# A change to a kernel

A Trainium2 kernel in raw Bass. Each change is traced through the code before it is run; then its result is given, and at the end why.

## The inputs

From the reference program:

~~~python
D_MODEL = 1024
BATCH = 1
SEQ = 512
DEPTH = 1
DEC_BATCH = 1
DEC_SEQ = 64
PAST_LEN = 128
CHUNK = 64
H_M = 4
HD_M = 128
D_M = H_M * HD_M
CONV_W = 4
H_FOX = 8
HD_FOX = 64
D_FOX = H_FOX * HD_FOX
FOX_BLOCK = 128
H_MEM = 4
HD_MEM = 128
D_MEM = H_MEM * HD_MEM
N_MEM = 256
N_BRANCH = 3
SPLIT_SIZES = (D_M, D_M, D_M, D_M, H_M, H_M, D_FOX, D_FOX, D_FOX, H_FOX, D_MEM, N_BRANCH * D_MODEL)
N_IN = 4 * D_M + 2 * H_M + 3 * D_FOX + H_FOX + D_MEM + N_BRANCH * D_MODEL
PEER_HEADS = 8
PEER_DQ = 256
N_KEYS = 128
N_EXPERTS = N_KEYS * N_KEYS
PEER_TOPK = 16
PEER_BLOCK = 256
EPS = 1e-6
kernel_name = 'hybrid_mlstm_fox_peer_stream'
~~~

The reference program's inputs, by name, type and shape:

~~~text
x_prompt: float32 [1, 512, 1024]
x_sample: float32 [1, 64, 1024]
mem_prompt: float32 [1, 256, 1024]
cache_fox_k: float32 [1, 1, 128, 8, 64]
cache_fox_v: float32 [1, 1, 128, 8, 64]
cache_fox_lf: float32 [1, 1, 128, 8]
state_mlstm_c: float32 [1, 1, 4, 128, 128]
state_mlstm_n: float32 [1, 1, 4, 128]
state_mlstm_m: float32 [1, 1, 4]
state_conv: float32 [1, 1, 3, 1024]
cache_mem_k: float32 [1, 1, 256, 4, 128]
cache_mem_v: float32 [1, 1, 256, 4, 128]
norm_mix: float32 [1, 1024]
w_in: float32 [1, 1024, 7184]
conv_w: float32 [1, 4, 1024]
conv_b: float32 [1, 1024]
b_m_i: float32 [1, 4]
b_m_f: float32 [1, 4]
norm_m_head: float32 [1, 512]
b_fox_f: float32 [1, 8]
norm_mem: float32 [1, 1024]
w_mem_kv: float32 [1, 1024, 1024]
w_up_m: float32 [1, 512, 1024]
w_up_f: float32 [1, 512, 1024]
w_up_c: float32 [1, 512, 1024]
w_out: float32 [1, 1024, 1024]
norm_ffn: float32 [1, 1024]
peer_wq: float32 [1, 1024, 2048]
peer_keys: float32 [1, 8, 2, 128, 128]
peer_u: float32 [1, 16384, 1024]
peer_v: float32 [1, 16384, 1024]
norm_final: float32 [1024]
~~~

## The kernel

This version passes the check below. Parts that the changes do not touch are left out, as marked.

~~~python
from contextlib import ExitStack
import concourse.bass as bass
from concourse import mybir
F32 = mybir.dt.float32
BF16 = mybir.dt.bfloat16
U32 = mybir.dt.uint32
ALU = mybir.AluOpType
ACT = mybir.ActivationFunctionType
AX = mybir.AxisListType
P = 128
D = 1024
KT = D // P
TP, TS = 512, 64
T = TP + TS
HALF = T // 2
NTT = 5
NMEM = 256
PAST = 128
HM, HF, HC = 4, 8, 4
FD = 64
NB = 3
EPS = 1e-6
NPH = 8
NKEY = 128
TOPK = 16
NHC = NPH * 2
NCH = 128
GRP = 4
NG = NCH // GRP
SQRT_HM = 128 ** -0.5
N_T, N_SMALL, N_MEMK, N_MEMV, N_MV, N_FV = 8, 1, 4, 4, 4, 4
U_T = 0
U_SMALL = U_T + N_T
U_MEMK = U_SMALL + N_SMALL
U_MEMV = U_MEMK + N_MEMK
U_MV = U_MEMV + N_MEMV
U_FV = U_MV + N_MV
U_FILL = U_FV + N_FV
N_JP = 4
N_PROJ, N_GATE = 16, N_JP * 2 * NB
U_MERGE = U_FILL + N_PROJ + N_GATE
U_OUT = U_MERGE + N_JP * NB
U_WQ = U_OUT + KT
U_PEER = U_WQ + NHC
U_V = U_PEER + NCH
RAW, RING = 4, 8
MQ, MK, FQ, FK, CQ, MO = 0, 4, 8, 12, 16, 20
FILL_SLOTS = [MO + k for k in range(4)] + [FQ + k for k in range(12)]
PRE_TILES = 4
PIECE = 8
H_PIECES = (N_PROJ - PRE_TILES) * 6 // HM
GATE_SLOTS = 8
C_MIX, C_FFN, C_FIN, C_MEM, C_HEAD, C_CW, C_CB, C_ZB, C_IB = 0, 8, 16, 24, 32, 36, 68, 76, 77
N_PAR = 78
TBLK = 96
NBLK = T // TBLK
GT = 4
BODY = RING
J_G = 6
G_BODY = 2 * BODY
J_END = J_G + T // GT // G_BODY
PIECES = 8
N_TK = 21
N_MD, N_MA = 9, 8
def attention_items():
    items = [("fox", 2 * hp + hh, qi) for hp in range(HF // 2) for qi in range(NTT) for hh in range(2)]
    return items + [("mem", h, qi) for h in range(HC) for qi in range(NTT)]
def out_slot(kind, h):
    return h // 2 if kind == "fox" else 4 + h
def columns(kind, qi):
    if kind == "mem":
        return NMEM
    return (qi + 1) * P if qi < 4 else PAST + TS
def scale_of(kind):
    return FD ** -0.5 if kind == "fox" else 128 ** -0.5
def out_index(i):
    nf = HF * NTT
    return i // 2 if i < nf else nf // 2 + i - nf
def norms_before(t):
    if t < PRE_TILES:
        return 0
    if t >= N_PROJ:
        return HM
    h, first = (t - PRE_TILES) // 3, (t - PRE_TILES) % 3 == 0
    return max(h - 1, 0) if first else h
def fill_index(x):
    return x + 2 * norms_before(x // 2)
def norm_index(h):
    return 2 * (PRE_TILES + 3 * (h + 1) + 1 + h) if h < HM - 1 else 2 * (N_PROJ + HM - 1)
def gate_pieces(i):
    n, total = (HF + HC) * NTT, 6 * N_GATE
    return range(6 * N_PROJ + total * i // n, 6 * N_PROJ + total * (i + 1) // n)
def gate_halves(i):
    return [p // 3 for p in gate_pieces(i) if p % 3 == 2]
def acc_slot(j):
    return CQ + j % 4
def merged_count(j):
    return 4 * (j // 2) + 3 + j % 2
def program(nc, a, o):
    ctx = ExitStack()
    with ctx:
        BASE = (nc.sbuf_base + 63) // 64 * 64
        used = [BASE]
        def place(name, offset, shape, dt):
            return nc.alloc_sbuf_tensor_at(name, shape, dt, offset=offset)
        def sb(name, shape, dt):
            size = 2 if dt == BF16 else 4
            n = size
            for x in shape[1:]:
                n *= x
            t = place(name, used[0], shape, dt)
            used[0] += (n + 31) // 32 * 32
            return t
        def sem(name):
            return ctx.enter_context(nc.semaphore(name))
        ps = ctx.enter_context(nc.psum_tensor("ps", [P, 8, 512], F32))
# ... lines 117 to 131 left out
        ARENA = used[0]
# ... lines 133 to 136 left out
        mem_sq = place("mem_sq", ARENA + 8 * T * 4 + 8192, [P, KT, NMEM], F32)
        mem_h = place("mem_h", ARENA + 8 * T * 4 + 8192, [P, KT, NMEM], F32)
        mix_h = place("mix_h", ARENA + 8 * T * 4 + 16384, [P, KT, T], F32)
        used[0] = ARENA + 24 * T * 4
        V0 = used[0]
        mv = sb("mv", [P, NTT, 512], F32)
        fv = sb("fv", [P, NTT, 512], F32)
        qz = place("qz", V0, [P, 2, 2, T], F32)
        mg_hi = place("mg_hi", V0, [P, KT, T], BF16)
        mg_lo = place("mg_lo", V0 + KT * T * 2, [P, KT, T], BF16)
        mem_hi = place("mem_hi", V0, [P, KT, NMEM], BF16)
        mem_lo = place("mem_lo", V0 + 4096, [P, KT, NMEM], BF16)
        mkT = sb("mkT", [P, HC, NMEM], F32)
        mvN = sb("mvN", [P, 2, 512], F32)
# ... lines 151 to 153 left out
        vpast = sb("vpast", [P, 512], F32)
        W0 = used[0]
        wk = sb("wk", [P, 5, T], F32)
        R0 = used[0]
        lsig = sb("lsig", [40, T], F32)
        m_row = sb("m_row", [4, T], F32)
# ... lines 160 to 162 left out
        cS = sb("cS", [P, NTT, HM], F32)
        stage = place("stage", R0, [P, 2, T], F32)
        zrow = place("zrow", W0, [40, T], F32)
        trow = place("trow", W0 + 2304, [40, T], F32)
        st = sb("st", [P, 2, 4], F32)
        sm = sb("sm", [P, 2, TS], F32)
# ... lines 169 to 172 left out
        m0 = sb("m0", [4, 1], F32)
        xs = place("xs", W0 + 2 * T * 4, [P, KT, 3 + TS], F32)
        assert used[0] <= nc.sbuf_usable_end, used[0] - nc.sbuf_usable_end
        S = place("S", ARENA, [P, NTT, NHC, NKEY], F32)
        keys = place("keys", ARENA + 40960, [P, NHC, NKEY], F32)
        qr = place("qr", ARENA + 49152, [P, 2, T], F32)
        used[0] = ARENA + 40960
        sA = sb("sA", [P, NHC, NKEY], F32)
        sB = sb("sB", [P, NHC, NKEY], F32)
# ... lines 182 to 188 left out
        ab = sb("ab", [P, 2, NPH, TOPK], U32)
        abf = sb("abf", [P, 2, NPH, TOPK], F32)
        trip = sb("trip", [P, 3, NTT, P], F32)
        gs = sb("gs", [P, 2, NTT * NPH], F32)
        w16 = sb("w16", [P, T], BF16)
        eq = sA[:, :, :].rearrange("p a (k c) -> p (a k) c", c=TOPK)
        gsb = place("gsb", ARENA, [P, 2, P, TBLK], F32)
        assert used[0] <= ARENA + 2 * P * TBLK * 4
        used[0] = ARENA + 2 * P * TBLK * 4
        pair = sb("pair", [P, 4, T], F32)
        hot_hi = sb("hot_hi", [P, 2, GT, P], BF16)
        hot_lo = sb("hot_lo", [P, 2, GT, P], BF16)
        hot2 = sb("hot2", [P, 2, GT, P], BF16)
        hb = sb("hb", [P, 2, T], F32)
        tcol = causal[:, 0:2 * 4 * GT].rearrange("p (a c u) -> p a c u", a=2, c=4)
        assert used[0] <= nc.sbuf_usable_end, used[0] - nc.sbuf_usable_end
        used[0] = ARENA
        W_hi = sb("W_hi", [P, 2, GRP, T], BF16)
        W_lo = sb("W_lo", [P, 2, GRP, T], BF16)
        Gb = sb("Gb", [P, 2, NBLK, GRP, TBLK], F32)
        Hb = sb("Hb", [P, 2, GRP, T], F32)
        wb = sb("wb", [P, 2, T], F32)
        fin_sq = sb("fin_sq", [P, KT, T], F32)
        fin_y = sb("fin_y", [P, KT, T], F32)
        gd = nc.dram_tensor("gd", (NBLK, P, NCH, TBLK), F32, kind="Internal").ap()
        hd = nc.dram_tensor("hd", (NCH, P, T), F32, kind="Internal").ap()
        gz = nc.dram_tensor("gz", (N_GATE, P, T), F32, kind="Internal").ap()
        raw_loaded = [sem(f"raw_loaded{i}") for i in range(RAW)]
        hi_ready, lo_ready, unit_used = sem("hi_ready"), sem("lo_ready"), sem("unit_used")
        mem_in, x_in, par_in, small_in, cw_in = sem("mem_in"), [sem("x_in0"), sem("x_in1")], sem("par_in"), sem("small_in"), sem("cw_in")
        keys_in = sem("keys_in")
        consts, filled = sem("consts"), sem("filled")
        n_sq, n_ssq, n_rms, n_inv = sem("n_sq"), sem("n_ssq"), sem("n_rms"), sem("n_inv")
        n_scaled, n_hi, n_lo = sem("n_scaled"), sem("n_hi"), sem("n_lo")
        t_evac, nat_evac, memk_evac = sem("t_evac"), sem("nat_evac"), sem("memk_evac")
        row_dve, row_act, c_turned, cS_ready = sem("row_dve"), sem("row_act"), sem("c_turned"), sem("cS_ready")
        xs_ready, conv_step, conv_y, conv_done = sem("xs_ready"), sem("conv_step"), sem("conv_y"), sem("conv_done")
        early_out, late_out, conv_out = sem("early_out"), sem("late_out"), sem("conv_out")
        m_bc, m_s, m_arg, m_exp, m_mask = sem("m_bc"), sem("m_s"), sem("m_arg"), sem("m_exp"), sem("m_mask")
        m_sw, m_acc, m_act, m_dve, m_ssq = sem("m_sw"), sem("m_acc"), sem("m_act"), sem("m_dve"), sem("m_ssq")
        m_kt, m_st = sem("m_kt"), sem("m_st")
        nb_sq, nb_hi, nb_dve, mo_sig = sem("nb_sq"), sem("nb_hi"), sem("nb_dve"), sem("mo_sig")
        q_apart, cum_zero = sem("q_apart"), sem("cum_zero")
        a_sc, a_max, a_neg, a_exp = sem("a_sc"), sem("a_max"), sem("a_neg"), sem("a_exp")
        a_rcp, a_norm, a_tr, a_pt = sem("a_rcp"), sem("a_norm"), sem("a_tr"), sem("a_pt")
        a_pv, a_oh, a_ol = sem("a_pv"), sem("a_oh"), sem("a_ol")
        g_ready, g_sig, g_prod, g_acc, g_mhi, g_mlo = (
            sem("g_ready"), sem("g_sig"), sem("g_prod"), sem("g_acc"), sem("g_mhi"), sem("g_mlo"))
        fill_half, fill_evac = sem("fill_half"), sem("fill_evac")
        gate_out = [sem("gate_out0"), sem("gate_out1")]
        gate_in = [sem(f"gate_in{i}") for i in range(GATE_SLOTS)]
        x2_ready = sem("x2_ready")
        q_evac, s_ready, s_evac = sem("q_evac"), sem("s_ready"), sem("s_evac")
        tk, tk_exp, tk_turned, soft, paired = sem("tk"), sem("tk_exp"), sem("tk_turned"), sem("soft"), sem("paired")
        b_col, b_hot, b_prod, b_evac, b_written = (
            sem("b_col"), sem("b_hot"), sem("b_prod"), sem("b_evac"), [sem("b_written0"), sem("b_written1")])
        h_written = [sem("h_written0"), sem("h_written1")]
        gh_in = [sem("gh_in0"), sem("gh_in1")]
        gelu_done, w_mul, w_hi_done, w_lo_done = sem("gelu_done"), sem("w_mul"), sem("w_hi_done"), sem("w_lo_done")
        v_ready, acc_done = sem("v_ready"), sem("acc_done")
        y_out = sem("y_out")
        items = attention_items()
        block = ctx.enter_context(nc.Block())
        @block.sync
        def _(sp):
            def load(src, slot, first, need):
                if not first:
                    sp.wait_ge(lo_ready, need)
                sp.dma_start(raw[:, slot, :], src).then_inc(raw_loaded[slot], 16)
            sp.wait_ge(x_in[0], 16)
            for n in range(RAW):
                load(a["units"][n], n, True, 0)
            with sp.Fori(1, U_PEER // RAW) as i:
                for k in range(RAW):
                    load(a["units"][i * RAW + k], k, False, i * RAW + k - RAW + 1)
            for n in range(U_PEER // RAW * RAW, U_PEER):
                load(a["units"][n], n % RAW, False, n - RAW + 1)
            with sp.Fori(0, NCH // RAW) as i:
                for k in range(RAW):
                    load(a["u_units"][i * RAW + k], (U_PEER + k) % RAW, False, i * RAW + (U_PEER + k - RAW + 1))
            for k in range(GRP):
                load(a["v_units"][k], (U_V + k) % RAW, False, U_V + k - RAW + 1)
            def load_gh(g, pg, need):
                if need is not None:
                    sp.wait_ge(w_mul, need)
                sp.dma_start(Gb[:, pg, :, :, :].rearrange("e b c t -> e b (c t)"),
                             gd[:, :, bass.ds(g * GRP, GRP), :].rearrange("b e c t -> e b (c t)")).then_inc(gh_in[pg], 16)
                sp.dma_start(Hb[:, pg, :, :], hd[bass.ds(g * GRP, GRP)].rearrange("c e t -> e c t")).then_inc(gh_in[pg], 16)
            def load_group(g, pg):
                load_gh(g, pg, (g - 1) * GRP)
                for k in range(GRP):
                    load(a["v_units"][g * GRP + k], (U_V + k) % RAW, False, g * GRP + (U_V + k - RAW + 1))
            for b in range(2):
                sp.wait_ge(b_written[b], NBLK // 2 * PIECES * 16)
                sp.wait_ge(h_written[b], 8 * (NCH - 2 * GRP))
            load_gh(0, 0, None)
            for k in range(GRP, 2 * GRP):
                load(a["v_units"][k], (U_V + k) % RAW, False, U_V + k - RAW + 1)
            load_gh(1, 1, None)
            with sp.Fori(0, (NG - 4) // 2) as i:
                for b in range(2):
                    load_group(i * 2 + 2 + b, b)
            for b in range(2):
                sp.wait_ge(h_written[b], 8 * NCH)
            for g in range(NG - 2, NG):
                load_group(g, g % 2)
            for k in range(0, KT, 2):
                sp.wait_ge(n_scaled, 3 * KT + k + 2)
                sp.dma_start(o["y"][:, k:k + 2, :], fin_y[:, k:k + 2, :]).then_inc(y_out, 16)
            sp.wait_ge(y_out, KT // 2 * 16)
        @block.gpsimd
        def _(pool):
            pool.memset(ones[:, :], 1.0).then_inc(consts, 1)
            pool.memset(ident[:, :], 0.0).then_inc(filled, 1)
            pool.memset(identb[:, :], 0.0).then_inc(filled, 1)
            pool.memset(causal[:, :], 1.0).then_inc(filled, 1)
            pool.memset(maskneg[:, :], 0.0).then_inc(filled, 1)
            pool.memset(epsb[:, :], EPS).then_inc(consts, 1)
            pool.memset(oneb[:, :], 1.0).then_inc(consts, 1)
            pool.memset(cum[:, :], 0.0).then_inc(cum_zero, 1)
            pool.iota(iota[:, :], [[1, P]], base=0, channel_multiplier=0,
# ... lines 310 to 318 left out
            def low_half(n, k):
                pool.wait_ge(hi_ready, n + 1)
                pool.tensor_tensor(w_lo[:, k % RING, :], raw[:, k % RAW, :], w_hi[:, k % RING, :],
                                   ALU.subtract).then_inc(lo_ready, 1)
# ... lines 323 to 331 left out
        def _(act):
            for half in range(2):
                rows = slice(half * KT // 2, (half + 1) * KT // 2)
                act.dma_start(xT[:, rows, :], a["xT"][:, rows, :]).then_inc(x_in[half], 16)
            act.dma_start(par[:, :], a["par"]).then_inc(par_in, 16)
            def load_small():
                act.wait_ge(cum_zero, 1)
                act.dma_start(cum[32:40, TP:TP + PAST], a["lf_past"]).then_inc(small_in, 16)
                act.dma_start(c0[:, :, :], a["c0"]).then_inc(small_in, 16)
                act.dma_start(n0[:, :], a["n0"]).then_inc(small_in, 16)
                act.dma_start(m0[:, :], a["m0"].rearrange("a h -> h a")).then_inc(small_in, 16)
                act.dma_start(m0b[:, :], a["m0"].broadcast_to((P, HM))).then_inc(small_in, 16)
                act.dma_start(kc[:, :, :], a["kc"]).then_inc(small_in, 16)
                act.dma_start(vc[:, :, :], a["vc"]).then_inc(small_in, 16)
                act.dma_start(kpast[:, :, :], a["kpast"]).then_inc(small_in, 16)
                act.dma_start(vpast[:, :], a["vpast"]).then_inc(small_in, 16)
            def square(x, sq, ready=None):
                for k in range(KT):
                    if ready:
                        act.wait_ge(*ready(k))
                    act.activation(sq[:, k, :], x[:, k, :], ACT.Square).then_inc(n_sq, 1)
            def root(i, out, sums):
                act.wait_ge(n_ssq, i + 1)
                act.activation(out, sums, ACT.Sqrt, bias=epsb[:, 0:1], scale=1.0 / D).then_inc(n_rms, 1)
            def high(i, h, hi):
                for k in range(KT):
                    act.wait_ge(n_scaled, KT * i + k + 1)
                    act.activation(hi[:, k, :], h[:, k, :], ACT.Copy).then_inc(n_hi, 1)
            def high_half(n, k, load_count=None):
                act.wait_ge(raw_loaded[k % RAW], load_count)
                act.activation(w_hi[:, k % RING, :], raw[:, k % RAW, :], ACT.Copy).then_inc(hi_ready, 1)
            def high_unit(n):
                if n >= RING:
                    act.wait_ge(unit_used, n - RING + 1)
                high_half(n, n, 16 * (n // RAW + 1))
            act.wait_ge(consts, 8)
# ... lines 368 to 388 left out
            def silu(c):
                act.wait_ge(conv_y, c + 1)
                act.activation(proj[:, c, :], wk[:, 3 + c % 2, :], ACT.Silu).then_inc(conv_done, 1)
            for q in range(N_MEMK):
                act.wait_ge(unit_used, U_MEMK + q + 1)
                act.activation(mkT[:, q, :], ps[:, 2 + q % 2, 0:NMEM], ACT.Copy).then_inc(memk_evac, 1)
                high_unit(U_MEMK + q + RING)
# ... lines 396 to 407 left out
            for first, buf, convs in ((U_MV, mv, (3, 4)), (U_FV, fv, (5, 6, 7))):
# ... lines 409 to 412 left out
                act.activation(buf[:, 0:4, :], ps[:, 4:8, :], ACT.Copy).then_inc(nat_evac, 1)
                act.activation(buf[0:TS, 4, :], ps[0:TS, 2 if buf is mv else 3, :], ACT.Copy).then_inc(nat_evac, 1)
            act.wait_ge(nat_evac, 5)
            act.dma_start(o["fv_p"], fv[:, 0:4, :]).then_inc(early_out, 16)
            act.dma_start(o["fv_s"], fv[0:TS, 4, :]).then_inc(early_out, 16)
            def fill_out(x):
                t, half = x // 2, x % 2
                if half:
                    act.wait_ge(unit_used, U_FILL + t + 1)
                else:
                    act.wait_ge(fill_half, t + 1)
# ... lines 424 to 427 left out
                else:
# ... lines 429 to 431 left out
                    if g >= 2 and not half:
                        act.wait_ge(gate_out[g % 2], g // 2 * 16)
                act.activation(dst, ps[:, 6 + half, 0:HALF], ACT.Copy).then_inc(fill_evac, 1)
                if half:
                    if g >= 0:
# ... lines 437 to 454 left out
            def head_square(h):
                act.wait_ge(m_dve, N_MD * h + 7)
                if h:
                    act.wait_ge(nb_dve, 4 * (h - 1) + 2)
                act.activation(wk[:, 4, :], proj[:, MK + h, :], ACT.Square).then_inc(nb_sq, 1)
            def head_roots(h):
                for half in range(2):
                    act.wait_ge(m_ssq, 2 * h + half + 1)
                    act.activation(wk[:, 4, half * HALF:(half + 1) * HALF], ps[:, 6 + half, 0:HALF], ACT.Sqrt,
                                   bias=epsb[:, 0:1], scale=1.0 / P).then_inc(fill_evac, 1)
            def head_high(h):
                act.wait_ge(nb_dve, 4 * h + 3)
                act.activation(proj_b[:, MO + h, 0, :], proj[:, MK + h, :], ACT.Copy).then_inc(nb_hi, 1)
# ... lines 468 to 525 left out
            def out_high(i):
                kind, h, qi = items[i]
                if kind == "fox" and h % 2 == 0:
                    return
                slot, n = out_slot(kind, h), P if qi < 4 else TS
                if i == 1:
                    act.wait_ge(late_out, 6 * 16)
                act.wait_ge(a_pv, i + 1)
                act.activation(proj_b[:, slot, 0, qi * P:qi * P + n], ps[:, 4 + out_index(i) % 2, 0:n],
                               ACT.Copy).then_inc(a_oh, 1)
            def load_gate(r):
                act.dma_start(proj[:, FQ + r % GATE_SLOTS, :], gz[r]).then_inc(gate_in[r % GATE_SLOTS], 16)
# ... lines 538 to 570 left out
            def merged_high(j):
                act.wait_ge(g_acc, merged_count(j))
                act.activation(mg_hi[:, j, :], proj[:, acc_slot(j), :], ACT.Copy).then_inc(g_mhi, 1)
            for r in range(N_GATE):
                gate = proj[:, FQ + r % GATE_SLOTS, :]
# ... lines 576 to 590 left out
            for n in range(U_OUT, U_WQ):
                high_unit(n + RING)
            square(xT, proj[:, 0:KT, :], lambda k: (x2_ready, k + 1))
            act.dma_start(keys[:, :, :], a["keysT"]).then_inc(keys_in, 16)
            root(2, wk[:, 1, :].rearrange("p (a b) -> p a b", a=2), ps[:, 4:6, 0:HALF])
            high(2, proj[:, 8:8 + KT, :], act_hi)
            for q in range(NHC):
                n = U_WQ + q
                act.wait_ge(unit_used, n + 1)
                if q >= 2:
                    act.wait_ge(s_ready, q - 1)
                act.activation(qr[:, q % 2, :].rearrange("p (a b) -> p a b", a=2),
                               ps[:, 2 * (q % 2):2 * (q % 2) + 2, 0:HALF], ACT.Copy).then_inc(q_evac, 1)
                high_unit(n + RING)
            def chunk(j, k, first=False):
                c = j * BODY + k
                act.wait_ge(unit_used, j * BODY + (U_PEER + k + 1))
                if not (first and k < 2):
                    act.wait_ge(h_written[k % 2], j * (16 * BODY // 2) + 16 * (k // 2))
                act.activation(hb[:, k % 2, :].rearrange("p (a b) -> p a b", a=2),
                               ps[:, 2 * (k % 2):2 * (k % 2) + 2, 0:HALF], ACT.Gelu_apprx_tanh).then_inc(gelu_done, 1)
                high_half(None, U_PEER + k, j * 32 + 16 * ((U_PEER + RING + k) // RAW + 1))
                act.wait_ge(gelu_done, j * BODY + (k + 1))
                act.dma_start(hd[bass.ds(c, 1)].rearrange("c e t -> e (c t)"), hb[:, k % 2, :]).then_inc(h_written[k % 2], 16)
            def write_piece(blk, b, piece, evacuated):
                rows = slice(piece * (NCH // PIECES), (piece + 1) * (NCH // PIECES))
                act.wait_ge(b_evac, evacuated)
                act.dma_start(gd[bass.ds(blk, 1), :, rows, :].rearrange("o e c t -> (o e) (c t)"),
                              gsb[:, b, rows, :].rearrange("e c t -> e (c t)")).then_inc(b_written[b], 16)
            steps = TBLK // GT
            def three_bodies(it, first=False):
                for jj in range(3):
                    for k in range(BODY):
                        chunk(it * 3 + (J_G + jj), k)
                        at_chunk = jj * BODY + k
                        for e in range(2):
                            s = 2 * at_chunk + e
                            b, at = s // steps, (s % steps) * GT
                            act.wait_ge(b_prod, it * (2 * steps) + s + 1)
                            if at == 0 and b == 0 and not first:
                                act.wait_ge(b_written[0], it * (PIECES * 16))
                            if at == 0 and b == 1 and not first:
                                act.wait_ge(b_written[1], it * (PIECES * 16))
                            act.activation(gsb[:, b, :, at:at + GT].rearrange("p k u -> p u k"),
                                           ps[:, 4 + e, :].rearrange("p (u k) -> p u k", u=GT), ACT.Copy).then_inc(b_evac, 1)
                        if at_chunk < PIECES and not first:
                            write_piece(it * 2 - 1, 1, at_chunk, it * (2 * steps))
                        if steps // 2 <= at_chunk < steps // 2 + PIECES:
                            write_piece(it * 2, 0, at_chunk - steps // 2, it * (2 * steps) + steps)
            for k in range(BODY):
                chunk(0, k, first=True)
            with act.Fori(1, J_G) as j:
                for k in range(BODY):
                    chunk(j, k)
            act.wait_ge(tk, NTT * N_TK)
            act.activation(trip[:, 2, :, :], trip[:, 2, :, :], ACT.Exp).then_inc(tk_exp, 1)
            act.wait_ge(paired, 1)
            three_bodies(0, first=True)
            with act.Fori(1, NBLK // 2) as it:
                three_bodies(it)
            for k in range(BODY):
                if k < 4:
                    for piece in range(k * PIECES // 4, (k + 1) * PIECES // 4):
                        write_piece(NBLK - 1, 1, piece, T // GT)
                chunk(J_END, k)
            def second(g, b, more):
                if g is not None:
                    act.wait_ge(unit_used, g * GRP + (U_V - GRP))
                for k in range(GRP):
                    act.wait_ge(w_mul, (0 if g is None else g * GRP) + k + 1)
                    act.activation(W_hi[:, b, k, :], wb[:, k % 2, :], ACT.Copy).then_inc(w_hi_done, 1)
                if more:
                    for k in range(GRP):
                        act.wait_ge(unit_used, g * GRP + (U_V - GRP + k + 1))
                        high_half(None, U_V + (0 if b else GRP) + k, loads(g, k))
            def loads(g, k):
                return g * 16 + 16 * ((U_V + GRP + k) // RAW + 1)
            second(None, 0, False)
            with act.Fori(0, (NG - 2) // 2) as i:
                for b in range(2):
                    second(i * 2 + (1 + b), (1 + b) % 2, True)
            second(NG - 1, (NG - 1) % 2, False)
            square(xT, fin_sq, lambda k: (acc_done, (NG - 1) * KT + k + 1))
            root(3, wb[:, 0, :].rearrange("p (a b) -> p a b", a=2), ps[:, 0:2, 0:HALF])
        @block.vector
        def _(dve):
            def norm(i, x, col, rs, h, hi, lo):
                dve.wait_ge(n_rms, i + 1)
                dve.reciprocal(rs, rs).then_inc(n_inv, 1)
                dve.wait_ge(n_inv, i + 1)
                for k in range(KT + 1):
                    if k < KT:
                        dve.scalar_tensor_tensor(out=h[:, k, :], in0=x[:, k, :], scalar=par[:, col + k:col + k + 1],
                                                 in1=rs, op0=ALU.mult, op1=ALU.mult).then_inc(n_scaled, 1)
                    if k and hi is not None:
                        dve.wait_ge(n_hi, KT * i + k)
                        dve.tensor_tensor(lo[:, k - 1, :], h[:, k - 1, :], hi[:, k - 1, :], ALU.subtract).then_inc(n_lo, 1)
            dve.wait_ge(par_in, 16)
            norm(0, xT, C_MIX, wk[:, 1, :], mix_h, act_hi, act_lo)
            def copy_tile(k):
                dve.wait_ge(unit_used, U_T + k + 1)
                dve.tensor_copy(proj[:, k, :].rearrange("p (a b) -> p a b", a=2),
                                ps[:, 2 * (k % 2):2 * (k % 2) + 2, 0:HALF]).then_inc(t_evac, 1)
            for k in range(2):
                copy_tile(k)
# ... lines 696 to 703 left out
            def row(ins, wait=True):
                rd[0] += 1
                ins.then_inc(row_dve, 1)
                if wait:
                    dve.wait_ge(row_dve, rd[0])
            two = lambda x: x.rearrange("p (a b) -> p a b", a=2)
            step = 0
            for c in range(KT):
# ... lines 712 to 726 left out
                if c == 0:
                    dve.wait_ge(unit_used, U_SMALL + 1)
                    row(dve.tensor_scalar(two(zrow[:, :]), ps[0:40, 0:2, 0:HALF], par[0:40, C_ZB:C_ZB + 1], None,
                                          ALU.add), False)
# ... lines 731 to 756 left out
            def head_root(h):
                dve.wait_ge(fill_evac, norm_index(h) + 2)
                dve.reciprocal(wk[:, 4, :], wk[:, 4, :]).then_inc(nb_dve, 1)
            def head_scale(h):
                out = proj[:, MK + h, :]
                dve.wait_ge(nb_dve, 4 * h + 1)
                dve.scalar_tensor_tensor(out=out, in0=out, scalar=par[:, C_HEAD + h:C_HEAD + h + 1],
                                         in1=wk[:, 4, :], op0=ALU.mult, op1=ALU.mult).then_inc(nb_dve, 1)
                dve.wait_ge(nb_dve, 4 * h + 2)
                dve.wait_ge(mo_sig, 1)
                dve.tensor_tensor(out, out, proj[:, MO + h, :], ALU.mult).then_inc(nb_dve, 1)
            def head_low(h):
                dve.wait_ge(nb_hi, h + 1)
                dve.tensor_tensor(proj_b[:, MO + h, 1, :], proj[:, MK + h, :], proj_b[:, MO + h, 0, :],
                                  ALU.subtract).then_inc(nb_dve, 1)
            for h in range(HM):
# ... lines 773 to 776 left out
                def argument(j):
                    q = 5 * h + j
                    n = TP - P * j if j < 4 else TS
                    rows = P if j < 4 else TS
                    src = ps[0:rows, 2, P * j:TP] if j < 4 else ps[0:rows, 3, 0:TS]
                    if q >= 2:
                        dve.wait_ge(m_acc, q - 1)
                    dve.tensor_scalar(wk[0:rows, j % 2, 0:n], src, cS[0:rows, j, h:h + 1], 0.0, ALU.add,
                                      ALU.min).then_inc(m_arg, 1)
                def weigh(j):
                    q = 5 * h + j
                    n = TP - P * j if j < 4 else TS
                    rows = P if j < 4 else TS
                    buf = wk[0:rows, j % 2, :]
                    dve.wait_ge(m_exp, q + 1)
                    dve.tensor_tensor(buf[:, 0:rows], buf[:, 0:rows], causal[0:rows, 0:rows], ALU.mult).then_inc(m_mask, 1)
                    dve.wait_ge(m_mask, q + 1)
                    dve.wait_ge(m_s, q + 1)
                    dve.scalar_tensor_tensor(out=buf[:, 0:n], in0=ps[0:rows, j % 2, 0:n], scalar=SQRT_HM,
                                             in1=buf[:, 0:n], op0=ALU.mult, op1=ALU.mult).then_inc(m_sw, 1)
# ... lines 797 to 830 left out
            def maxima(i):
                kind, h, qi = items[i]
                n, cols = P if qi < 4 else TS, columns(kind, qi)
                dve.wait_ge(a_sc, i + 1)
                if i >= 2:
                    dve.wait_ge(a_norm, i - 1)
                dve.reduce_max(st[0:n, i % 2, 3:4], ps[0:n, i % 2, 0:cols], AX.X).then_inc(a_max, 1)
                dve.wait_ge(a_max, i + 1)
                dve.tensor_scalar(st[0:n, i % 2, 0:1], st[0:n, i % 2, 3:4], -scale_of(kind), None,
                                  ALU.mult).then_inc(a_neg, 1)
            def out_low(i):
                kind, h, qi = items[i]
                if kind == "fox" and h % 2 == 0:
                    return
                slot, n, x = out_slot(kind, h), P if qi < 4 else TS, out_index(i)
                if i == 1:
                    dve.wait_ge(late_out, 6 * 16)
                dve.wait_ge(a_oh, x + 1)
                dve.tensor_tensor(proj_b[:, slot, 1, qi * P:qi * P + n], ps[:, 4 + x % 2, 0:n],
                                  proj_b[:, slot, 0, qi * P:qi * P + n], ALU.subtract).then_inc(a_ol, 1)
            dve.wait_ge(fill_evac, fill_index(2 * N_PROJ - 1) + 1)
            def queries_apart(hp):
                for hh in range(2):
                    rows = slice(FD * hh, FD * hh + FD)
                    last = dve.tensor_copy(qz[rows, hp % 2, hh, :], proj[rows, FQ + hp, :])
                last.then_inc(q_apart, 1)
# ... lines 857 to 882 left out
            def merged_low(j):
                dve.wait_ge(g_mhi, j + 1)
                dve.tensor_tensor(mg_lo[:, j, :], proj[:, acc_slot(j), :], mg_hi[:, j, :], ALU.subtract).then_inc(g_mlo, 1)
            for r in range(N_GATE):
                jp, b, j2 = r // 6, r % 6 // 2, r % 2
                gate = proj[:, FQ + r % GATE_SLOTS, :]
                acc = proj[:, acc_slot(2 * jp + j2), :]
                if b == 0 and jp >= 2:
                    dve.wait_ge(g_mlo, 2 * (jp - 2) + j2 + 1)
                dve.wait_ge(g_sig, r + 1)
                if j2:
                    dve.wait_ge(unit_used, U_MERGE + r // 2 + 1)
                else:
                    dve.wait_ge(g_ready, r // 2 + 1)
# ... lines 897 to 907 left out
            for j in range(KT):
                dve.wait_ge(unit_used, U_OUT + j + 1)
                dve.tensor_tensor(two(xT[:, j, :]), ps[:, 2 * (j % 2):2 * (j % 2) + 2, 0:HALF], two(xT[:, j, :]),
                                  ALU.add).then_inc(x2_ready, 1)
            dve.wait_ge(x2_ready, KT)
            norm(2, xT, C_FFN, wk[:, 1, :], proj[:, 8:8 + KT, :], act_hi, act_lo)
            dve.wait_ge(n_lo, 3 * KT)
            dve.memset(S[64:128, 4, :, :], 0.0)
            for q in range(NHC):
# ... lines 917 to 922 left out
                def step(ins, wait=True):
                    k[0] += 1
                    ins.then_inc(tk, 1)
                    if wait:
                        dve.wait_ge(tk, i * N_TK + k[0])
                def hold():
                    dve.memset(gs[:, 0, :], 0.0)
# ... lines 930 to 992 left out
            def one_hots(i, first=False):
                for c in range(2):
                    if not first:
                        dve.wait_ge(b_prod, i * 2 + c - 1)
                    dve.tensor_copy(tcol[:, c, :, :], pair[:, :, bass.ds(i * (2 * GT) + c * GT, GT)]).then_inc(b_col, 1)
                    dve.wait_ge(b_col, i * 2 + c + 1)
                    for u in range(GT):
                        dve.tensor_scalar(hot2[:, c, u, :], iota[:, :], tcol[:, c, 1, u:u + 1], None, ALU.is_equal)
                        for x, hot in ((2, hot_hi), (3, hot_lo)):
                            last = dve.tensor_scalar(hot[:, c, u, :], iota[:, :], tcol[:, c, 0, u:u + 1],
                                                     tcol[:, c, x, u:u + 1], ALU.is_equal, ALU.mult)
                    last.then_inc(b_hot, 1)
            one_hots(0, first=True)
            with dve.Fori(1, T // GT // 2) as i:
                one_hots(i)
            def w_low(c, pg, k):
                dve.wait_ge(w_hi_done, c + 1)
                dve.tensor_tensor(W_lo[:, pg, k, :], wb[:, k % 2, :], W_hi[:, pg, k, :], ALU.subtract).then_inc(w_lo_done, 1)
            def peer_w(g, pg, loads):
                dve.wait_ge(gh_in[pg], loads)
                for k in range(GRP):
                    c = g * GRP + k
                    if k >= 2:
                        dve.wait_ge(w_lo_done, c - 1)
                    dve.tensor_tensor(wb[:, k % 2, :].rearrange("p (b t) -> p b t", b=NBLK),
                                      Hb[:, pg, k, :].rearrange("p (b t) -> p b t", b=NBLK),
                                      Gb[:, pg, :, k, :], ALU.mult).then_inc(w_mul, 1)
                    if k:
                        w_low(c - 1, pg, k - 1)
                w_low(g * GRP + GRP - 1, pg, GRP - 1)
            def peer_acc(g):
                for d in range(KT):
                    if d < KT - 1:
                        dve.wait_ge(v_ready, g * (KT - 1) + d + 1)
                    else:
                        dve.wait_ge(unit_used, g * GRP + (U_V + GRP))
                    dve.tensor_tensor(two(xT[:, d, :]), ps[:, 2 * (d % 4):2 * (d % 4) + 2, 0:HALF], two(xT[:, d, :]),
                                      ALU.add).then_inc(acc_done, 1)
            peer_w(0, 0, 32)
            with dve.Fori(0, (NG - 2) // 2) as i:
                for b in range(2):
                    g = i * 2 + (1 + b)
                    dve.wait_ge(w_lo_done, g * GRP)
                    peer_w(g, (1 + b) % 2, i * 32 + (32 if b == 0 else 64))
                    peer_acc(g - 1)
            dve.wait_ge(w_lo_done, (NG - 1) * GRP)
            peer_w(NG - 1, (NG - 1) % 2, 16 * NG)
            peer_acc(NG - 2)
            peer_acc(NG - 1)
            norm(3, xT, C_FIN, wb[:, 0, :], fin_y, None, None)
        @block.tensor
        def _(pe):
            def sums(i, sq, out, n):
                for k in range(KT):
                    pe.wait_ge(n_sq, KT * i + k + 1)
                    for half in range(len(out)):
                        last = pe.matmul(out[half], ones[:, :], sq[:, k, half * n:(half + 1) * n],
                                         start=(k == 0), stop=(k == KT - 1))
                last.then_inc(n_ssq, 1)
            def tile(slot, rhs_hi, rhs_lo, bank, kts=KT, width=P, c0_=0, n=HALF, halves=2, ready=None):
                for k in range(kts):
                    if ready is not None:
                        pe.wait_ge(n_lo, ready + k + 1)
                    col = k * width + c0_
                    for w, x in ((w_hi, rhs_hi), (w_hi, rhs_lo), (w_lo, rhs_hi)):
                        for half in range(halves):
                            last = pe.matmul(ps[:, bank + half, 0:n], w[:, slot, col:col + P],
                                             x(k)[:, half * n:(half + 1) * n],
                                             start=(k == 0 and w is w_hi and x is rhs_hi),
                                             stop=(k == kts - 1 and w is w_lo))
                return last
            def natural(first, u, hi, lo, frames, banks):
                n = first + u
                pe.wait_ge(lo_ready, n + 1)
                for (f0, nf), bank in zip(frames, banks):
                    for k2 in range(2):
                        k = 2 * u + k2
                        for x, w in ((hi, w_hi), (lo, w_hi), (hi, w_lo)):
                            last = pe.matmul(ps[0:nf, bank, :], x[:, k, f0:f0 + nf],
                                             w[:, n % RING, k2 * 512:(k2 + 1) * 512],
                                             start=(k == 0 and x is hi and w is w_hi), stop=(k == KT - 1 and w is w_lo))
                last.then_inc(unit_used, 1)
            a_hi, a_lo = (lambda k: act_hi[:, k, :]), (lambda k: act_lo[:, k, :])
            pe.wait_ge(consts, 8)
            sums(0, mix_sq, [ps[:, 0, 0:HALF], ps[:, 1, 0:HALF]], HALF)
            pe.wait_ge(n_rms, 1)
            for k in range(N_T):
# ... lines 1080 to 1082 left out
                if k >= 2:
                    pe.wait_ge(t_evac, k - 1)
                tile((U_T + k) % RING, a_hi, a_lo, 2 * (k % 2), ready=None if k else 0).then_inc(unit_used, 1)
            pe.wait_ge(lo_ready, U_SMALL + 1)
            pe.wait_ge(t_evac, N_T)
            tile(U_SMALL % RING, a_hi, a_lo, 0).then_inc(unit_used, 1)
            pe.wait_ge(n_rms, 2)
            for q in range(N_MEMK):
                pe.wait_ge(lo_ready, U_MEMK + q + 1)
                if q >= 2:
                    pe.wait_ge(memk_evac, q - 1)
                tile((U_MEMK + q) % RING, lambda k: mem_hi[:, k, :], lambda k: mem_lo[:, k, :], 2 + q % 2, n=NMEM,
                     halves=1, ready=None if q else KT).then_inc(unit_used, 1)
            for u in range(N_MEMV):
                natural(U_MEMV, u, mem_hi, mem_lo, [(0, P), (P, P)], [4, 5])
# ... lines 1098 to 1106 left out
            def fill(p):
# ... lines 1108 to 1113 left out
                for m in range(part * PIECE, (part + 1) * PIECE):
                    k = m // 3
                    w, x = ((w_hi, act_hi), (w_hi, act_lo), (w_lo, act_hi))[m % 3]
                    last = pe.matmul(ps[:, 6 + half, 0:HALF], w[:, n % RING, k * P:(k + 1) * P],
                                     x[:, k, half * HALF:(half + 1) * HALF], start=(m == 0), stop=(m == 3 * KT - 1))
                if part == 2:
                    last.then_inc(unit_used if half else fill_half, 1)
            for p in range(6 * PRE_TILES):
                fill(p)
            def head_sums(h):
                pe.wait_ge(nb_sq, h + 1)
                for half in range(2):
                    pe.wait_ge(fill_evac, norm_index(h) + half - 1)
                    pe.matmul(ps[:, 6 + half, 0:HALF], ones[:, :], wk[:, 4, half * HALF:(half + 1) * HALF],
                              start=True, stop=True).then_inc(m_ssq, 1)
# ... lines 1129 to 1146 left out
                def scores(j):
                    q = 5 * h + j
                    if j >= 2:
                        pe.wait_ge(m_sw, q - 1)
                    if j < 4:
                        pe.matmul(ps[:, j % 2, 0:TP - P * j], kT[:, P * j:P * (j + 1)], qT[:, P * j:TP],
                                  start=True, stop=True).then_inc(m_s, 1)
                    else:
                        pe.matmul(ps[0:TS, 0, 0:TS], kT[:, TP:T], qT[:, TP:T], start=True, stop=True).then_inc(m_s, 1)
# ... lines 1156 to 1218 left out
            def att_values(i):
                kind, h, qi = items[i]
                n, cols = P if qi < 4 else TS, columns(kind, qi)
                blocks = [(b * P, min(P, cols - b * P)) for b in range((cols + P - 1) // P)]
                pe.wait_ge(a_norm, i + 1)
                if i >= 2:
                    pe.wait_ge(a_pt, i - 1)
                for b, (s0, ns) in enumerate(blocks):
                    last = pe.transpose(ps[0:ns, 2 + i % 2, b * P:b * P + n], wk[0:n, i % 2, s0:s0 + ns], ident[0:n, 0:n])
                last.then_inc(a_tr, 1)
            def att_out(i):
# ... lines 1230 to 1236 left out
                r0 = FD * (h % 2) if kind == "fox" else 0
                rows = FD if kind == "fox" else P
                for b, (s0, ns) in enumerate(blocks):
                    if kind == "mem":
# ... lines 1241 to 1243 left out
                    else:
                        v = vpast[:, FD * h:FD * (h + 1)] if b == 0 else fv[0:TS, 4, FD * h:FD * (h + 1)]
                    last = pe.matmul(ps[r0:r0 + rows, 4 + x % 2, 0:n], v, wk[0:ns, 2 + i % 2, b * P:b * P + n],
                                     start=(b == 0), stop=(b == len(blocks) - 1))
                last.then_inc(a_pv, 1)
# ... lines 1249 to 1257 left out
                pieces = list(gate_pieces(i))
                for p in pieces:
                    fill(p)
                att_values(i)
                if i >= 1:
                    att_out(i - 1)
            att_out(len(items) - 1)
            branch_slot = [MO, 0, 4]
            pe.wait_ge(a_ol, HF * NTT // 2 + HC * NTT)
            pe.wait_ge(fill_evac, 2 * (N_PROJ + N_GATE + HM))
            pe.wait_ge(nb_dve, 4 * HM)
            for u in range(N_JP * NB):
                n, s0 = U_MERGE + u, branch_slot[u % NB]
                pe.wait_ge(lo_ready, n + 1)
                for j2 in range(2):
                    r = 2 * u + j2
                    if r >= 4:
                        pe.wait_ge(g_prod, r - 3)
                    last = tile(n % RING, lambda k: proj_b[:, s0 + k, 0, :], lambda k: proj_b[:, s0 + k, 1, :],
                                2 * (r % 4), kts=4, width=2 * P, c0_=j2 * P)
                    last.then_inc(unit_used if j2 else g_ready, 1)
            pe.wait_ge(g_mlo, KT)
            pe.wait_ge(g_prod, N_GATE)
            for j in range(KT):
                n = U_OUT + j
                pe.wait_ge(lo_ready, n + 1)
                if j >= 2:
                    pe.wait_ge(x2_ready, j - 1)
                tile(n % RING, lambda k: mg_hi[:, k, :], lambda k: mg_lo[:, k, :], 2 * (j % 2)).then_inc(unit_used, 1)
            sums(2, proj[:, 0:KT, :], [ps[:, 4, 0:HALF], ps[:, 5, 0:HALF]], HALF)
            def key_scores(q):
                pe.wait_ge(q_evac, q + 1)
                if q >= 2:
                    pe.wait_ge(s_evac, q - 1)
                for t in range(NTT):
                    n = P if t < 4 else TS
                    bank, col = (4 + 2 * (q % 2), t * P) if t < 4 else (5 + 2 * (q % 2), 0)
                    last = pe.matmul(ps[0:n, bank, col:col + NKEY], qr[:, q % 2, t * P:t * P + n], keys[:, q, :],
                                     start=True, stop=True)
                last.then_inc(s_ready, 1)
            pe.wait_ge(n_rms, 3)
            pe.wait_ge(keys_in, 16)
            for q in range(NHC):
                n = U_WQ + q
                pe.wait_ge(lo_ready, n + 1)
                if q >= 2:
                    pe.wait_ge(q_evac, q - 1)
                tile(n % RING, a_hi, a_lo, 2 * (q % 2), ready=None if q else 2 * KT).then_inc(unit_used, 1)
                if q:
                    key_scores(q - 1)
            key_scores(NHC - 1)
            pe.wait_ge(q_evac, NHC)
            def chunk(j, k, first=False):
                pe.wait_ge(lo_ready, j * BODY + (U_PEER + k + 1))
                if not (first and k < 2):
                    pe.wait_ge(gelu_done, j * BODY + (k - 1))
                tile((U_PEER + k) % RING, a_hi, a_lo, 2 * (k % 2)).then_inc(unit_used, 1)
            def g_step(j, k, e, first=False):
                s = j * G_BODY + (2 * k + e - J_G * G_BODY)
                pe.wait_ge(b_hot, s + 1)
                if not (first and k == 0):
                    pe.wait_ge(b_evac, s - 1)
                for u in range(GT):
                    pe.matmul(ps[:, 4 + e, u * P:(u + 1) * P], hot2[:, e, u, :], hot_hi[:, e, u, :], start=True, stop=False)
                    last = pe.matmul(ps[:, 4 + e, u * P:(u + 1) * P], hot2[:, e, u, :], hot_lo[:, e, u, :],
                                     start=False, stop=True)
                last.then_inc(b_prod, 1)
# ... lines 1325 to 1331 left out
            for c in range(3):
                if c == 2:
                    pe.wait_ge(soft, 4)
                bank = 4 if c == 1 else 6
                for t in range(NTT):
                    last = pe.transpose(ps[:, bank + t // 4, (t % 4) * P:(t % 4 + 1) * P], trip[:, c, t, :], ident[:, :])
                last.then_inc(tk_turned, 1)
            pe.wait_ge(paired, 1)
# ... lines 1340 to 1348 left out
            with pe.Fori(J_END, NCH // BODY) as j:
                for k in range(BODY):
                    chunk(j, k)
            pe.wait_ge(b_evac, T // GT)
            pe.wait_ge(gelu_done, NCH)
            def peer_v(g, b, first=False):
                pe.wait_ge(lo_ready, g * GRP + (U_V + GRP))
                pe.wait_ge(w_lo_done, g * GRP + GRP)
                for d in range(KT):
# ... lines 1358 to 1360 left out
                    for k in range(GRP):
# ... lines 1362 to 1368 left out
                        if d == KT - 1:
                            last.then_inc(unit_used, 1)
                    if d < KT - 1:
                        last.then_inc(v_ready, 1)
# ... lines 1373 to 1379 left out
_OUTS = {
# ... lines 1381 to 1384 left out
def kernel(**x):
# ... lines 1386 to 1391 left out
    def channels(v):
        return v.reshape((-1, P) + v.shape[1:]).swapaxes(0, 1)
    def tiles(w, width=P):
        k, c = w.shape
        return w.reshape(k // P, P, c // width, width).transpose(2, 1, 0, 3).reshape(c // width, P, -1)
    def pairs(w):
        return w.reshape(4, 2, P, 512).transpose(0, 2, 1, 3).reshape(4, P, 1024)
# ... lines 1399 to 1443 left out
    a = {k: nc.dram_tensor(f"in_{k}", v.shape, mybir.dt.from_np(v.dtype), kind="ExternalInput").ap()
         for k, v in ins.items()}
    o = {k: nc.dram_tensor(f"out_{k}", s, F32, kind="ExternalOutput").ap() for k, s in _OUTS.items()}
    program(nc, a, o)
    r = run(nc, [{f"in_{k}": v for k, v in ins.items()}], core_ids=[0]).results[0]
    r = {k: r[f"out_{k}"] for k in _OUTS}
    def rows(v):
        return v.transpose(2, 1, 0).reshape(v.shape[2], -1)
    y, fk = rows(r["y"]), rows(r["fk"])
# ... lines 1453 to 1468 left out
~~~

## The check

Each version is built for the chip and then run in the instruction-level simulator with its race detector on. The run must end, and the outputs must be finite and agree with the reference within bounds. A version can fail by a data race, a semaphore race, a deadlock, NaN or inf, wrong values, a read of memory that it has not written, or a refusal by the build. The simulator fills memory that was never written with NaN and refuses most reads of bytes that still belong to an earlier tile.

## Change 1, to the kernel above

~~~diff
--- before.py
+++ after.py
@@ -242,6 +242,7 @@
         tk, tk_exp, tk_turned, soft, paired = sem("tk"), sem("tk_exp"), sem("tk_turned"), sem("soft"), sem("paired")
         b_col, b_hot, b_prod, b_evac, b_written = (
             sem("b_col"), sem("b_hot"), sem("b_prod"), sem("b_evac"), [sem("b_written0"), sem("b_written1")])
+        first_piece = sem("first_piece")
         h_written = [sem("h_written0"), sem("h_written1")]
         gh_in = [sem("gh_in0"), sem("gh_in1")]
         gelu_done, w_mul, w_hi_done, w_lo_done = sem("gelu_done"), sem("w_mul"), sem("w_hi_done"), sem("w_lo_done")
@@ -278,13 +279,16 @@
                 load_gh(g, pg, (g - 1) * GRP)
                 for k in range(GRP):
                     load(a["v_units"][g * GRP + k], (U_V + k) % RAW, False, g * GRP + (U_V + k - RAW + 1))
+            sp.wait_ge(b_written[0], NBLK // 2 * PIECES * 16)
+            sp.wait_ge(b_written[1], (NBLK // 2 - 1) * PIECES * 16)
+            sp.wait_ge(first_piece, 16)
             for b in range(2):
-                sp.wait_ge(b_written[b], NBLK // 2 * PIECES * 16)
                 sp.wait_ge(h_written[b], 8 * (NCH - 2 * GRP))
             load_gh(0, 0, None)
             for k in range(GRP, 2 * GRP):
                 load(a["v_units"][k], (U_V + k) % RAW, False, U_V + k - RAW + 1)
             load_gh(1, 1, None)
+            sp.wait_ge(b_written[1], (NBLK // 2 * PIECES - 1) * 16)
             with sp.Fori(0, (NG - 4) // 2) as i:
                 for b in range(2):
                     load_group(i * 2 + 2 + b, b)
@@ -612,11 +616,12 @@
                 high_half(None, U_PEER + k, j * 32 + 16 * ((U_PEER + RING + k) // RAW + 1))
                 act.wait_ge(gelu_done, j * BODY + (k + 1))
                 act.dma_start(hd[bass.ds(c, 1)].rearrange("c e t -> e (c t)"), hb[:, k % 2, :]).then_inc(h_written[k % 2], 16)
-            def write_piece(blk, b, piece, evacuated):
+            def write_piece(blk, b, piece, evacuated, done=None):
                 rows = slice(piece * (NCH // PIECES), (piece + 1) * (NCH // PIECES))
                 act.wait_ge(b_evac, evacuated)
                 act.dma_start(gd[bass.ds(blk, 1), :, rows, :].rearrange("o e c t -> (o e) (c t)"),
-                              gsb[:, b, rows, :].rearrange("e c t -> e (c t)")).then_inc(b_written[b], 16)
+                              gsb[:, b, rows, :].rearrange("e c t -> e (c t)"))\
+                    .then_inc(b_written[b] if done is None else done, 16)
             steps = TBLK // GT
             def three_bodies(it, first=False):
                 for jj in range(3):
@@ -648,11 +653,11 @@
             three_bodies(0, first=True)
             with act.Fori(1, NBLK // 2) as it:
                 three_bodies(it)
+            write_piece(NBLK - 1, 1, 0, T // GT, first_piece)
             for k in range(BODY):
-                if k < 4:
-                    for piece in range(k * PIECES // 4, (k + 1) * PIECES // 4):
-                        write_piece(NBLK - 1, 1, piece, T // GT)
                 chunk(J_END, k)
+                if k + 1 < PIECES:
+                    write_piece(NBLK - 1, 1, k + 1, T // GT)
             def second(g, b, more):
                 if g is not None:
                     act.wait_ge(unit_used, g * GRP + (U_V - GRP))
@@ -1049,10 +1054,10 @@
                         last = pe.matmul(out[half], ones[:, :], sq[:, k, half * n:(half + 1) * n],
                                          start=(k == 0), stop=(k == KT - 1))
                 last.then_inc(n_ssq, 1)
-            def tile(slot, rhs_hi, rhs_lo, bank, kts=KT, width=P, c0_=0, n=HALF, halves=2, ready=None):
+            def tile(slot, rhs_hi, rhs_lo, bank, kts=KT, width=P, c0_=0, n=HALF, halves=2, ready=None, split=n_lo):
                 for k in range(kts):
                     if ready is not None:
-                        pe.wait_ge(n_lo, ready + k + 1)
+                        pe.wait_ge(split, ready + k + 1)
                     col = k * width + c0_
                     for w, x in ((w_hi, rhs_hi), (w_hi, rhs_lo), (w_lo, rhs_hi)):
                         for half in range(halves):
@@ -1276,14 +1281,14 @@
                     last = tile(n % RING, lambda k: proj_b[:, s0 + k, 0, :], lambda k: proj_b[:, s0 + k, 1, :],
                                 2 * (r % 4), kts=4, width=2 * P, c0_=j2 * P)
                     last.then_inc(unit_used if j2 else g_ready, 1)
-            pe.wait_ge(g_mlo, KT)
             pe.wait_ge(g_prod, N_GATE)
             for j in range(KT):
                 n = U_OUT + j
                 pe.wait_ge(lo_ready, n + 1)
                 if j >= 2:
                     pe.wait_ge(x2_ready, j - 1)
-                tile(n % RING, lambda k: mg_hi[:, k, :], lambda k: mg_lo[:, k, :], 2 * (j % 2)).then_inc(unit_used, 1)
+                tile(n % RING, lambda k: mg_hi[:, k, :], lambda k: mg_lo[:, k, :], 2 * (j % 2),
+                     ready=None if j else 0, split=g_mlo).then_inc(unit_used, 1)
             sums(2, proj[:, 0:KT, :], [ps[:, 4, 0:HALF], ps[:, 5, 0:HALF]], HALF)
             def key_scores(q):
                 pe.wait_ge(q_evac, q + 1)
~~~

### Trace

1. The hunks in diff order.
 - A new semaphore `first_piece`.
 - SP tail: the `b_written` waits become 384 on index 0, 256 on index 1, and `first_piece` 16. A later `b_written[1]` wait is added after `load_gh(1, 1, None)`. The buffers behind it are `Gb`, `Hb` and DRAM `gd`, `hd`.
 - `write_piece` gains `done`, which selects the semaphore. It reads `gsb` and writes `gd`.
 - ACT last body: piece 0 of block 5 goes before the chunks on `first_piece`. Pieces 1..7 go after chunks 0..6.
 - `tile` gains `split=n_lo`.
 - Output projection: `pe.wait_ge(g_mlo, KT)` is removed, and tile j=0 waits on `g_mlo` per k. This involves `mg_hi`, `mg_lo` and PSUM banks 0..3.

2. Constants: T=576, NBLK=6, steps=24, J_END=6+144//16=15, PIECES=8, NG=32. ACT's `three_bodies(it)` writes block 2it-1 through index 1 for it=1,2, which is 16 pieces, so `b_written[1]` reaches 256. Block 5 then adds pieces 1..7, which is 112, for a total of 368. The later SP wait is (24-1)*16=368, so it is met. `b_written[0]` gets blocks 0, 2 and 4, which is 24 pieces and 384. `first_piece` gets one increment of 16. No wait is beyond reach.

3. Can the wait for 256 be met by partial increments of the block 5 pieces while an earlier piece is unfinished? In `three_bodies(2)`, at s=24 (at_chunk 12), ACT executes `act.wait_ge(b_written[1], it * (PIECES * 16))`, which is 256. The block 3 pieces were issued at at_chunk 0..7. All sixteen have therefore landed before ACT issues any block 5 piece. The count 256 is unambiguous.

4. Does `load_gh(0, 0, None)` read unwritten `gd`? It reads channels 0..3 of every block, and `load_gh(1, 1, None)` reads channels 4..7. Piece 0 holds rows 0..15 of block 5, and `first_piece` covers it. The other blocks are covered by 384 and 256. From g=2 the 368 wait precedes `load_group`, so pieces 1..7 have landed. For `hd`, `h_written[b]` at 8*120=960 is 60 stores per parity, hence chunks 0..119. Groups 0 and 1 are inside, and so are groups 2..29. DRAM reads close.

5. The old waits of 384 on both indices also protected SBUF, since `gsb` is placed at ARENA and the later buffers restart there with `used[0] = ARENA`. Offsets from ARENA in bytes:
 - `W_hi` 0..9216 (2*4*576*2).
 - `W_lo` 9216..18432.
 - `Gb` 18432..36864 (2*6*4*96*4).
 - `Hb` 36864..55296 (2*4*576*4), with slot 1 at 46080..55296.
 - `wb` 55296..59904 (2*576*4).
 All sizes are multiples of 32, so no padding shifts them.
 - `gsb` half 0 is 0..49152 and half 1 is 49152..98304. One piece is 16*96*4=6144 bytes. Piece 0 of half 1 is 49152..55296, and piece 1 is 55296..61440.

6. Do the `Gb` and `Hb` loads overlap a store still reading `gsb`? `Gb` and `Hb` slot 0 lie in half 0, whose stores are complete at 384. `Hb` slot 1 reaches exactly 55296, the end of piece 0 of half 1, which `first_piece` covers. These loads are clean.

7. Does the write to `wb` overlap one? `wb[:, 0, :]` is 55296..57600 and `wb[:, 1, :]` is 57600..59904, both within piece 1 of half 1. The writer is DVE in `peer_w(0, 0, 32)`. It executes `dve.wait_ge(gh_in[pg], loads)` with 32. Then `dve.tensor_tensor(wb[:, k % 2, :]...` runs for k=0 and k=1. The `w_lo_done` wait starts only at k=2, and `w_low(0)` with its `w_hi_done` wait comes after the k=1 product. So the first two writes to `wb` depend on `gh_in[0]` alone.

8. What does `gh_in[0]` >= 32 imply? It implies SP had passed `b_written[0]` 384, `b_written[1]` 256, `first_piece` 16 and `h_written` 960. None of these includes piece 1 of block 5. The preceding SP loads of `v_units` 0..3 wait for `lo_ready` up to U_V. Unit U_V-1 is split at chunk(14,7), since 14*8+7+8=127, before the last body. They add no order with piece 1 either. The v units 4..7, which need splits from the last body, are loaded after `load_gh(0, 0, None)`.

9. When is piece 1 read? ACT runs `chunk(J_END, 0)` and then `write_piece(NBLK - 1, 1, 1, T // GT)`. That chunk needs PE's `unit_used` for chunk 120, a GELU, a high half and an `hd` store. The DMA then reads `gsb[:, 1, 16:32, :]` asynchronously. Its completion goes to `b_written[1]`, which DVE never waits on, and SP waits on it only after both `load_gh` calls. DVE's earlier `one_hots` work is tied to `b_prod`, not to a store. Nothing orders the DMA's read of 55296..61440 against DVE's write of 55296..59904. In the old code every block 5 store preceded the first `load_gh`, hence `gh_in` and the write.

10. The remaining regions: `W_hi` and `W_lo` lie in half 0, and their writes follow `gh_in[0]` (ACT's in `second(None, 0, False)` through `w_mul`, DVE's in `w_low` directly), hence SP's wait for 384, so they close. `fin_sq` and `fin_y` are written long after the 368 wait.

11. Output projection: tile j=0 waits for `g_mlo` k+1 before k. `merged_low(j)` waits `g_mhi` j+1 before its subtract, so `mg_hi` and `mg_lo` for k are ready, given that the merges run in index order as those counts imply. Tiles j>=1 follow the k=7 wait in PE order. `g_prod` 24 is kept, so the merge banks are free of DVE reads. The increments of `g_mlo` need no later PE work, so no cycle arises. This hunk closes, and `split=n_lo` leaves other callers unchanged.

12. Ranking: counts, DRAM coverage and the projection hold. The single fault is the `wb` alias: the block 5, piece 1 store reads bytes that DVE overwrites without any ordering. It is missing on every schedule, and stale pieces in `gd` would be only its consequence. The forecast is a data race on SBUF.

Verdict before the run: it fails with a data race (chance of passing: 4 in 100).

### Result

The version read memory that it had not written, or went out of bounds.

~~~text
RuntimeError: Attempt to read data for sbuf tensor gsb_119 (id: 76) accessed memory that's potentially conflicting with
  - wb_129 (line 105, 
~~~

## Trying a fix

Step 9 found it: the refused read of `gsb_119` is the block 5, piece 1 store, and `wb_129` is the tile of step 7 written over it. The message is cut after `line 105`. DVE must wait for `b_written[1]` at 368 before `peer_w(0, 0, 32)`.

~~~diff
--- before.py
+++ after.py
@@ -1034,4 +1034,5 @@
                     dve.tensor_tensor(two(xT[:, d, :]), ps[:, 2 * (d % 4):2 * (d % 4) + 2, 0:HALF], two(xT[:, d, :]),
                                       ALU.add).then_inc(acc_done, 1)
+            dve.wait_ge(b_written[1], (NBLK // 2 * PIECES - 1) * 16)
             peer_w(0, 0, 32)
             with dve.Fori(0, (NG - 2) // 2) as i:
~~~

The count 368 is the full total of 23 stores, so pieces 1 to 7 have been read before DVE writes `wb`. The last ACT body needs no later DVE work and SP still loads the v units, so no cycle arises. What remains is a second fault behind the first, such as the detector's view of interleaved `gd` stores and loads, or a left-out line in the output projection. Chance of passing: 85 in 100.

The patched version passed the check.

The run confirms that the wait closes the alias with no deadlock; it was not run on a chip. The patch cures the fault but over-orders: only piece 1 overlaps `wb`, yet 368 also covers pieces 2 to 7, so all of `peer_w(0, 0, 32)` is also held for those six stores. "DVE must wait for `b_written[1]` at 368" is too strong: moving piece 1 onto `first_piece`, with SP's wait on it at 32 and SP's later wait on `b_written[1]` lowered from 368 to 352, would also order it; this was not run.

## Why change 1 failed

A DMA's completion semaphore is what tells that its source has been read: the Trainium skill's DMA page gives it as the ordering a kernel author has. Before the change, SP's waits for 384 on both indices of `b_written` stood ahead of `load_gh(0, 0, None)`, so `gh_in[0]` carried that order on to DVE's first writes of `wb`.

A chip is exposed too, since the write depends on no semaphore that includes this store. If the write lands first, up to 12 rows of block 5 in `gd`, rows 16 to 27, hold products instead.

The trace in hindsight. Steps 5 to 9 reached the pair, the bytes and the missing wait. Step 12 went wrong on the report: "The forecast is a data race on SBUF." The check's text also says that the simulator "refuses most reads of bytes that still belong to an earlier tile", and `gsb` and `wb` are two names on one address range; here the refused read was under the old name. Step 9 already had a `gsb` store that can read after DVE's first `wb` write, so that refusal should have been weighed against the race report.

Step 12 also speaks of "stale pieces in `gd`". They would be new `wb` products, in up to 4608/384 = 12 rows. The counts in steps 2 to 4 and the offsets in step 5 recount correctly, and the patched version passed with them unchanged.

To carry over. When a wait for all stores is split so that later stores drain behind new work, compare each remaining store's byte range with every buffer placed over it, scratch tiles that an engine writes included. If the late access is a read under the old name, weigh the ownership refusal beside a race report.
